# A change to a kernel

A Trainium2 kernel in Tile. Each change is traced through the code before it is run; then its result is given, and at the end why.

## The inputs

From the reference program:

~~~python
D_MODEL = 1024
BATCH = 1
SEQ = 128
DEPTH = 2
DEC_BATCH = 1
DEC_SEQ = 512
PAST_LEN = 128
GRID_W = 64
N_MIXERS = 2
N_ATTN_LAYERS = (DEPTH + 1) // 2
N_REC_LAYERS = DEPTH // 2
N_HEADS = 16
N_KV_HEADS = 4
HEAD_DIM = D_MODEL // N_HEADS
AXIS_DIM = HEAD_DIM // 2
ATTN_WIDTH = N_HEADS * HEAD_DIM
KV_WIDTH = N_KV_HEADS * HEAD_DIM
Q_BLOCK = 128
ROPE_THETA = 10000.0
REC_EXPAND = 128
N_REC_HEADS = D_MODEL // REC_EXPAND
REC_DK = REC_EXPAND
REC_DV = D_MODEL // N_REC_HEADS
REC_KEY_WIDTH = N_REC_HEADS * REC_DK
REC_VAL_WIDTH = N_REC_HEADS * REC_DV
CHUNK = 16
NORM_EPS = 1e-6
LN_EPS = 1e-5
DEEPNORM_ALPHA = (2.0 * DEPTH) ** 0.25
DEEPNORM_BETA = (8.0 * DEPTH) ** -0.25
kernel_name = "hybrid_gqa_hgrn2_diffusion_step"
_drawn_inputs = setup_inputs
def setup_inputs(seed: int = 0) -> dict:
    key = jax.random.key(seed)
    ks = jax.random.split(key, 20)
    f32 = jnp.float32
    attn_in_w = 2 * ATTN_WIDTH + 2 * KV_WIDTH
    rec_in_w = 3 * REC_KEY_WIDTH + 2 * REC_VAL_WIDTH
    return {
        'x_prompt': jax.random.normal(ks[0], (BATCH, SEQ, D_MODEL), f32),
        'x_sample': jax.random.normal(ks[1], (DEC_BATCH, DEC_SEQ, D_MODEL), f32),
        'cache_k': jax.random.normal(ks[2], (DEC_BATCH, N_ATTN_LAYERS, PAST_LEN, N_KV_HEADS, HEAD_DIM), f32),
        'cache_v': jax.random.normal(ks[3], (DEC_BATCH, N_ATTN_LAYERS, PAST_LEN, N_KV_HEADS, HEAD_DIM), f32),
        'state_rec': 0.5 * jax.random.normal(ks[4], (DEC_BATCH, N_REC_LAYERS, 2, N_REC_HEADS, REC_DK, REC_DV), f32),
        'c': jax.random.normal(ks[5], (DEC_BATCH, D_MODEL), f32),
        'c_ctx': jax.random.normal(ks[6], (D_MODEL,), f32),
        'ada_w': 0.3 * D_MODEL ** -0.5 * jax.random.normal(ks[7], (DEPTH, D_MODEL, 3 * D_MODEL), f32),
        'ada_b': 0.02 * jax.random.normal(ks[8], (DEPTH, 3 * D_MODEL), f32),
        'attn_w_in': D_MODEL ** -0.5 * jax.random.normal(ks[9], (N_ATTN_LAYERS, D_MODEL, attn_in_w), f32),
        'attn_q_gain': 1.0 + 0.05 * jax.random.normal(ks[10], (N_ATTN_LAYERS, HEAD_DIM), f32),
        'attn_k_gain': 1.0 + 0.05 * jax.random.normal(ks[11], (N_ATTN_LAYERS, HEAD_DIM), f32),
        'attn_w_out': DEEPNORM_BETA * ATTN_WIDTH ** -0.5 * jax.random.normal(ks[12], (N_ATTN_LAYERS, ATTN_WIDTH, D_MODEL), f32),
        'rec_w_in': D_MODEL ** -0.5 * jax.random.normal(ks[13], (N_REC_LAYERS, D_MODEL, rec_in_w), f32),
        'rec_lower_bounds': 0.1 * jax.random.normal(ks[14], (DEPTH, 2, REC_KEY_WIDTH), f32),
        'rec_norm_gain': 1.0 + 0.05 * jax.random.normal(ks[15], (N_REC_LAYERS, REC_DV), f32),
        'rec_w_out': DEEPNORM_BETA * REC_VAL_WIDTH ** -0.5 * jax.random.normal(ks[16], (N_REC_LAYERS, REC_VAL_WIDTH, D_MODEL), f32),
        'ln_gain': 1.0 + 0.05 * jax.random.normal(ks[17], (DEPTH, D_MODEL), f32),
        'ln_bias': 0.02 * jax.random.normal(ks[18], (DEPTH, D_MODEL), f32),
    }
def setup_inputs(seed=0):
    import zlib
    import numpy as np
    out = dict(_drawn_inputs(seed))
    spreads = {}
    factors = {'cache_k': 8.0,
     'cache_v': 8.0,
     'state_rec': 8.0,
     'attn_q_gain': 8.0,
     'attn_w_out': 5.79,
     'rec_norm_gain': 28.04}
    for name, (base, spread) in spreads.items():
        noise = np.random.default_rng([zlib.crc32(name.encode()), seed]).standard_normal(out[name].shape)
        drawn = base * np.exp(spread * noise) if base else spread * noise
        out[name] = jnp.asarray(drawn.astype(out[name].dtype))
    for name, factor in factors.items():
        out[name] = (out[name] * factor).astype(out[name].dtype)
    return out
~~~

## The kernel

This version passes the check below. Parts that the changes do not touch are left out, as marked.

~~~python
import math
from collections import deque
from contextlib import ExitStack
import numpy as np
import concourse.bass as bass
import concourse.tile as tile
from concourse import mybir
from concourse._compat import with_exitstack
F32 = mybir.dt.float32
F32R = mybir.dt.float32r
U8 = mybir.dt.uint8
AF = mybir.ActivationFunctionType
ALU = mybir.AluOpType
AX = mybir.AxisListType
P = 128
D = 1024
KT = D // P
TS = 4
TT = 5
NT = TT * P
CW = 256
NH = 16
NKV = 4
HD = 64
RH = 8
GRID_W = 64
# ... lines 27 to 43 stand in the diff
D_ST = 3.0
D_OUT = 5.5
SLIP = 1.0
def view(t, off, dims):
    base = t[:]
    return bass.AP(base.tensor, base.offset + off, [list(base.ap[0])] + [list(d) for d in dims])
class Side:
    def __init__(self, *items):
        self.items = list(items)
    def step(self):
        while self.items:
            ready = self.items[0][2:]
# ... lines 56 to 63 left out
    def until(self, name):
        while any(i[0] == name for i in self.items):
            assert self.step()
    def finish(self):
        while self.step():
            pass
def weave(main, side, ratio):
    acc = 0.0
    for _ in main:
        acc += ratio
        while acc >= 1.0:
            acc -= 1.0
            side.step()
class Lane:
    def __init__(self):
        self.t, self.due, self.gens = 0.0, 0.0, deque()
    def add(self, gen):
# ... lines 81 to 96 left out
    def finish(self, left=0):
        while len(self.gens) > left:
            self.step()
def drain(gen):
    for _ in gen:
        pass
@with_exitstack
def hybrid_step(ctx: ExitStack, tc: tile.TileContext, a: dict, o: dict):
# ... lines 105 to 109 left out
    tiny = ctx.enter_context(pool("tiny", 4))
    rawp = ctx.enter_context(pool("rawp", 3))
# ... lines 112 to 115 left out
    def bank1(name):
        if "b1" not in pools:
            return bank2(name)[:, 0, :]
        return pools["b1"].tile([P, 512], F32, tag="b1", name=name)
    class Phase:
        def __init__(self, n2, n1):
            self.st = ExitStack()
            if n2:
                pools["b2"] = self.st.enter_context(pool("b2", n2, space=PSUM))
            pools.pop("b1", None)
            if n1:
                pools["b1"] = self.st.enter_context(pool("b1", n1, space=PSUM))
# ... lines 128 to 149 left out
    def rsqrt(out, in_, scale, eps):
        n = in_.shape[-1]
        t = tiny.tile([P, NKV * TT], F32, tag="rs", name="rs_t")
        nc.vector.tensor_scalar(t[:, :n], in_, scale, eps, ALU.mult, ALU.add)
        nc.gpsimd.tensor_tensor(out, t[:, :n], mhalf[:, :n], ALU.pow)
    ahead = deque()
    order = deque()
# ... lines 157 to 169 left out
                raw = (raw0 if start else rawp).tile([P, 1024], F32, tag="raw", name="raw")
# ... lines 171 to 175 left out
    def split_piece(hi, lo, src, lo_eng=None):
        pump()
        got, raw = ahead.popleft()
        assert got == src, (got, src)
        nc.scalar.copy(hi, raw)
        (lo_eng or nc.gpsimd).tensor_tensor(lo, raw, hi.bitcast(F32), ALU.subtract)
        pump()
    LEAD_LO = [(nc.gpsimd, nc.vector)[i] for i in LEAD]
    rings = []
    turn = {"whi": 0, "wlo": 0}
# ... lines 186 to 189 left out
    class Weights:
        def __init__(self, name, c, engs=None):
            self.h, self.l = [], []
            for i in range(2):
                hi = wtile([P, 1024], F32R, tag="whi", name="whi")
                lo = wtile([P, 1024], F32R, tag="wlo", name="wlo")
                split_piece(hi, lo, (name, c, i), engs and engs[i])
                self.h.append(hi[:].rearrange("p (k n) -> p k n", k=4))
                self.l.append(lo[:].rearrange("p (k n) -> p k n", k=4))
        def hi(self, k):
            return self.h[k // 4][:, k % 4, :]
        def lo(self, k):
            return self.l[k // 4][:, k % 4, :]
    def take(src):
        pump()
        got, raw = ahead.popleft()
# ... lines 206 to 213 left out
    def ada_mms(ps, layer, c, i):
        ada_part(ps, i, take((f"ada_w{layer}", c, i)))
    def ada_whole(ps, c):
        raw = take(("ada_w0", c))
        for i in range(2):
            ada_part(ps, i, raw[:, i * 1024:(i + 1) * 1024])
    def ada_row(ps, eng=nc.scalar.copy):
        row = rowp.tile([P, CW], F32, tag="row", name="row")
        eng(row, ps[:, :CW])
        return row
    def ada_out(layer, c, row):
        part, c4 = divmod(c, 4)
        lead = layer == 0 and part < 2
        ps = bank1("adaps2")
        for j in range(2):
            nc.tensor.matmul(ps[:, 2 * j:2 * j + 2], row[:, j * P:(j + 1) * P], sel, start=True, stop=True)
        src = ps[:, :4].rearrange("p (a b) -> p a b", a=2)
        first = layer * 3 * KT + (c if lead else part * KT + 2 * c4)
        bias = view(small, 18 + first, [[KT if lead else 1, 2], [0, 2]])
        if lead:
            nc.vector.tensor_tensor(shsc[0][:, :, c, :], src, bias, ALU.add)
            return None
        if part < 2:
            nc.vector.tensor_tensor(shsc[layer][:, part, 2 * c4:2 * c4 + 2, :], src, bias, ALU.add)
            return None
        gcol = gcol1[:, c4] if layer else tiny.tile([P, 2, 2], F32, tag="gc", name="gcol")[:]
        nc.vector.tensor_tensor(gcol, src, bias, ALU.add)
        return None if layer else lambda: spread(layer, c4, gcol)
    def spread(layer, c4, gcol):
        ps = bank1("gateps")
        for s in range(2):
            for j in range(2):
# ... lines 246 to 271 stand in the diff
            nc.tensor.matmul(ps[:, :320], w.hi(k)[:, c], hhi[:, k, t], start=(k == 0), stop=False)
            nc.tensor.matmul(ps[:, :320], w.hi(k)[:, c], hlo[:, k, t], start=False, stop=False)
            nc.tensor.matmul(ps[:, :320], w.lo(k)[:, c], hhi[:, k, t], start=False, stop=(k == KT - 1))
    def tok_gen(out, w, tt, hhi, hlo):
        t = slice(tt * P, (tt + 1) * P)
        for k in range(KT):
            nc.tensor.matmul(out, hhi[:, k, t], w.hi(k), start=(k == 0), stop=False)
            nc.tensor.matmul(out, hhi[:, k, t], w.lo(k), start=False, stop=False)
            nc.tensor.matmul(out, hlo[:, k, t], w.hi(k), start=False, stop=(k == KT - 1))
            if k % 4 == 3:
                yield
    def halves(t):
        return t.rearrange("p (a b) -> p a b", a=2)
    xd = [a["xs"][tt * P:(tt + 1) * P, :] for tt in range(TS)] + [a["xp"]]
    x1d = [dram.tile([P, D], F32, name=f"x1d{tt}") for tt in range(TT)]
    x1a = [dram.tile([P, D], F32, name=f"x1a{tt}") for tt in range(TT)]
    yd = [o["ys"][tt * P:(tt + 1) * P, :] for tt in range(TS)] + [o["yp"]]
    def pieces(name, c, n=2):
        return [(name, c, i) for i in range(n)]
# ... lines 291 to 308 stand in the diff
    gate = [None, None]
    left = ctx.enter_context(ExitStack())
    right = ctx.enter_context(ExitStack())
    def lpool(name, bufs):
        return left.enter_context(pool(name, bufs))
    def rpool(name, bufs):
        return right.enter_context(pool(name, bufs, side="right"))
    hp = lpool("hp", 1)
    hhi = hp.tile([P, KT, NT], F32R, tag="hhi", name="hhi")
    hlo = hp.tile([P, KT, NT], F32R, tag="hlo", name="hlo")
    gsp = lpool("gsp", 1)
    h32 = gsp.tile([P, KT, NT], F32, tag="gs", name="h32")
    gate[0] = gsp.tile([P, 2, D], F32, tag="gate", name="gate0")
    qtab = rpool("qtab", 1)
    cosq = qtab.tile([P, TS, HD], F32, name="cosq")
    sinq = qtab.tile([P, TS, HD], F32, name="sinq")
    gains = qtab.tile([P, 2, HD], F32, name="gains")
    qg, kg = gains[:, 0], gains[:, 1]
# ... lines 327 to 329 left out
    prep = pq.enter_context(pool("prep", 1))
    wb = ExitStack()
    wpb = wb.enter_context(pool("wpb", 2))
# ... lines 333 to 337 left out
    def bank_any(name):
# ... lines 339 to 344 left out
        return pop[0].tile([P, 512], F32, tag="po", name=name)[:] if n == 2 else bank1(name)[:]
# ... lines 346 to 350 left out
    with pool("xin", 1) as xin:
        rope = xin.tile([P, 2, TS, HD], F32, name="rope")
# ... lines 353 to 377 left out
        def kv_split(i):
            hi = wtile([P, 1024], F32R, tag="whi", name="kvhi")
            lo = wtile([P, 1024], F32R, tag="wlo", name="kvlo")
            split_piece(hi, lo, ("attn_kv", 0, i), LEAD_LO[i % 2])
            wkv.append((hi, lo))
        def kv_mms(ft, tts=range(TT)):
            hi, lo = (w[:, ft % 2 * 512:(ft % 2 + 1) * 512] for w in wkv[ft // 2])
# ... lines 385 to 391 left out
        for ft in range(KT):
# ... lines 393 to 396 left out
            row = ada_row(ps, nc.vector.tensor_copy)
# ... lines 398 to 408 left out
    gs = gsp.tile([P, KT, NT], F32, tag="gs", name="gs")
# ... lines 410 to 418 left out
    def load_values(c):
        vrep[c] = kvp.tile([P, 24, HD], F32, tag="vrep", name="vrep", bufs=2)
        for i in range(4):
            nc.gpsimd.dma_start(vrep[c][32 * i:32 * i + 32], vd[c].rearrange("s (j p) d -> p (s j) d", j=4))
    UNITS = ((0, 2), (2, 2), (4, 1))
    def heads4(t, n):
        return t.rearrange("p (n h d) -> p n h d", n=n, h=4)
    def squares(ps, n, ss):
        w = n * CW
        sq = prep.tile([P, 2 * CW], F32, tag="sq", name="sq")
        nc.scalar.activation(sq[:, :w], ps[:, :w], AF.Square)
        nc.vector.tensor_reduce(ss, view(sq, 0, [[HD, 4 * n], [1, HD]]), AX.X, ALU.add)
    def rms_stat(ps, n):
        ss = tiny.tile([P, 8], F32, tag="ss", name="ss")
        squares(ps, n, ss[:, :4 * n])
        rstd = tiny.tile([P, 8], F32, tag="rstd", name="rstd")
        rsqrt(rstd[:, :4 * n], ss[:, :4 * n], 1.0 / HD, NORM_EPS)
# ... lines 436 to 447 stand in the diff
        if tt0 == TS:
# ... lines 449 to 459 stand in the diff
        return r
    def split_k(r, n, col):
        s2 = prep.tile([P, 1024], F32R, tag="s2", name="s2", bufs=2)
        sl = rtab.tile([P, 2 * CW], F32R, tag="sl", name="sl", bufs=2)
        nc.scalar.copy(view(s2, 0, [[P, 4 * n], [HD, 2], [1, HD]]), view(r, 0, [[HD, 4 * n], [0, 2], [1, HD]]))
        nc.vector.tensor_tensor(view(sl, 0, [[HD, 4 * n], [1, HD]]), view(r, 0, [[HD, 4 * n], [1, HD]]),
                                view(s2, 0, [[P, 4 * n], [1, HD]]).bitcast(F32), ALU.subtract)
        def back():
            for i in range(n):
                ps, ps2 = bank_any("kps"), bank_any("kps2")
                pr, pr2 = ps.bitcast(F32R), ps2.bitcast(F32R)
                for kv in range(NKV):
                    s = i * 512 + kv * P
                    nc.tensor.transpose(pr[:, kv * P:(kv + 1) * P], s2[:, s:s + P], identr)
                for j in range(2):
                    s = i * CW + j * P
                    nc.tensor.transpose(pr2[:, j * P:(j + 1) * P], sl[:, s:s + P], identr)
                c = slice(col + i * P, col + (i + 1) * P)
                nc.scalar.copy(kk[:, :, c], ps.rearrange("p (a b) -> p a b", a=NKV))
                for e in range(2):
# ... lines 480 to 491 stand in the diff
            for h in range(4):
                s = i * 512 + h * P
                nc.tensor.transpose(pr[:, h * P:(h + 1) * P], s2[:, s:s + P], identr)
# ... lines 495 to 529 stand in the diff
        pst.close()
        pools["b2"] = ph.st.enter_context(pool("b2", 2, space=PSUM))
        pop.append(ph.st.enter_context(pool("pop", 1, space=PSUM)))
    pop = []
    def lead_in(att):
        backs = deque()
        ws = {0: first_w}
        def settle():
            while backs:
                backs.popleft()()
        rk = rtab.tile([P, NKV * TT], F32, name="rk")
        def k_stats():
            ss = rtab.tile([P, NKV * TT], F32, name="ssk")
            for tt0, m in UNITS:
                t = kr[tt0] = rtab.tile([P, m * CW], F32, tag=f"kr{tt0}", name="kr")
# ... lines 545 to 555 left out
        def k_rope(n):
            tt0, m = UNITS[n]
# ... lines 558 to 560 left out
        def k_split(n):
            tt0, m = UNITS[n]
# ... lines 563 to 569 left out
        def q_stats():
            ss = rtab.tile([P, NKV * TT], F32, name="ssq")
# ... lines 572 to 574 left out
        def q_job(n):
            tt0, m = UNITS[n]
            r = rope_apply(rms_apply(q0[n], m, rq, NKV * tt0), tt0, m, cosq, sinq, qg)
            back = q_split(r, tt0, m, 0, Xs[0], bank_any)
# ... lines 579 to 583 left out
        for n, (tt0, m) in enumerate(UNITS):
            ps = bank_any("pmm")
            for i in range(m):
                drain(tok_gen(ps[:, i * CW:(i + 1) * CW], w, tt0 + i, hhi, hlo))
# ... lines 588 to 598 left out
        later = [lambda n=n: q_job(n) for n in range(3)] + [lambda: backs.append(split_k(ck, 1, 0))]
# ... lines 600 to 603 left out
        for ch in range(6, 10):
            if ch < 9:
                ws[ch + 1] = Weights("attn_w_in", ch + 1, LEAD_LO)
            w = ws.pop(ch)
            for mt in range(2):
                for j, (t0, t1) in enumerate(HALVES):
                    ps = bank_any("gps")
                    feat_mms(ps, w, mt, j, hhi, hlo)
                    nc.scalar.activation(gs[:, 2 * (ch - 6) + mt, t0:t1], ps[:, :320], AF.Silu)
                    step += 1
                    if step % 2 or not later:
                        settle()
                    if step % 2 and later:
                        later.pop(0)()
                    if step > 16 - EARLY:
                        next(att)
    def score_mms(out, X, c, h, t0, k0, k1):
        nc.tensor.matmul(out, X[:, h, t0:t0 + P], kk[:, c, k0:k1], start=True, stop=False)
# ... lines 622 to 637 stand in the diff
    nprob = [-1]
    def prob_tile(name):
        ring = [p for p, n in probs for _ in range(n)]
        nprob[0] += 1
        p = ring[nprob[0] % len(ring)]
        return p.tile([P, NT], F32, tag="p", name=name, bufs=dict(probs)[p])
    def prompt_unit(c):
        st = {}
        def front():
            X = Xs[c]
            psc = bank2("pscp")
            for h in range(4):
                score_mms(psc[:, 0, h * P:(h + 1) * P], X, c, h, TS * P, 640, 768)
            nm = tiny.tile([P, 4], F32, tag="nm", name="nmp")
            nc.vector.tensor_reduce(nm, psc[:, 0, :].rearrange("p (a b) -> p a b", a=4), AX.X, ALU.max, negate=True)
            p = st["p"] = prob_tile("pp")
            su = tiny.tile([P, 4], F32, tag="su", name="sup")
            for h in range(4):
                nc.scalar.activation(p[:, h * P:(h + 1) * P], psc[:, 0, h * P:(h + 1) * P], AF.Exp,
                                     bias=nm[:, h:h + 1], accum_out=su[:, h:h + 1])
            def scale():
                rs = tiny.tile([P, 4], F32, tag="rc", name="rcp")
# ... lines 660 to 670 stand in the diff
                for e in range(2):
                    for i in range(4):
                        r = slice(32 * i, 32 * i + 32)
                        t = T[r, :512].rearrange("p (a e j q) -> p e j a q", a=2, e=2, j=4)[:, e, j]
                        out = pots[i][e * HD:(e + 1) * HD, P:P + HD].rearrange("p (a q) -> p a q", a=2)
                        nc.tensor.matmul(out, vrep[c][r, 20 + j, :], t, start=(j == 0), stop=(j == 3))
        def gated(pots):
            for i in range(4):
# ... lines 679 to 686 stand in the diff
            score_mms(sc[:, n, :320], Xs[c], c, h, a * P, k0, k1)
        nm = tiny.tile([P, 4], F32, tag="nm", name="nm")
        nc.vector.tensor_reduce(nm[:, 0:1], sc[:, :, :320], AX.XY, ALU.max, negate=True)
        p = prob_tile("p")
        su = tiny.tile([P, 4], F32, tag="su", name="su")
        nc.scalar.activation(halves(p[:]), sc[:, :, :320], AF.Exp, bias=nm[:, 0:1], accum_out=su[:, 0:1])
        def scale():
            rs = tiny.tile([P, 4], F32, tag="rc", name="rc")
            nc.vector.reciprocal(rs[:, 0:1], su[:, 0:1])
            nc.gpsimd.tensor_scalar(p, p, rs[:, 0:1], 1.0, ALU.mult, ALU.mult)
        def trans():
# ... lines 698 to 705 stand in the diff
            for j in range(20):
                for e in range(2):
                    for i in range(4):
                        r = slice(32 * i, 32 * i + 32)
                        out = pots[i][e * HD:(e + 1) * HD, :P].rearrange("p (a q) -> p a q", a=TS)
                        nc.tensor.matmul(out, vrep[c][r, j, :], T[e][r, :, 32 * j:32 * j + 32],
                                         start=(j == 0), stop=(j == 19))
            if prompt:
                prompt[0](pots)
        for i in range(4):
            gt = view(gs, (2 * c + pr) * NT + 32 * i, [[P, TS], [1, 32]])
# ... lines 717 to 749 stand in the diff
    sm = rpool("sm", 4)
    probs.append((sm, 1))
    xq.append(rpool("xq1", 1))
    lbr = const.tile([P, 2, 2, RH], F32, name="lbr")
    tc.keep_in_program_order(nc.scalar.dma_start(lbr, a["lb"]))
    lbt = const.tile([P, 2, RH], F32, name="lbt")
    omlb = const.tile([P, 2, RH], F32, name="omlb")
    mx = const.tile([P, 2, RH], F32, name="mx")
    nc.vector.tensor_tensor(mx, lbr[:, 0], lbr[:, 1], ALU.max)
    for i in range(2):
        nc.vector.tensor_tensor(lbr[:, i], lbr[:, i], mx, ALU.subtract)
    nc.scalar.activation(lbr, lbr, AF.Exp)
    nc.vector.tensor_tensor(mx, lbr[:, 0], lbr[:, 1], ALU.add)
    nc.vector.reciprocal(mx, mx)
    for i in range(2):
        nc.vector.tensor_tensor(lbr[:, i], lbr[:, i], mx, ALU.mult)
    nc.vector.tensor_tensor(lbt, lbr[:, 0], lbr[:, 1], ALU.add)
# ... lines 767 to 804 stand in the diff
    rings[:] = [wr]
    ph = Phase(4, 0)
    h1p = rpool("h1p", 1)
    h1lo = h1p.tile([P, KT, NT], F32R, tag="h1lo", name="h1lo")
    cs = ExitStack()
    lnp = cs.enter_context(pool("lnp", 1, side="right"))
    wob = cs.enter_context(pool("wob", 1, side="right"))
    def out_mms(ps, tt, nh, ghi, glo, ks=range(KT)):
        t = slice(tt * P, (tt + 1) * P)
        for k in ks:
            hi, lo = wo[nh, k // 2]
            nc.tensor.matmul(ps[:, nh, :], ghi[:, k, t], hi[:, k % 2, :], start=(k == 0), stop=False)
            nc.tensor.matmul(ps[:, nh, :], ghi[:, k, t], lo[:, k % 2, :], start=False, stop=False)
            nc.tensor.matmul(ps[:, nh, :], glo[:, k, t], hi[:, k % 2, :], start=False, stop=(k == KT - 1))
    class Norm:
        def __init__(self, layer, tt, ps=None):
            self.layer, self.tt = layer, tt
            self.ps = bank2("outp") if ps is None else ps
            if layer == 0:
                self.x = lnp.tile([P, D], F32, tag="x", name="x", bufs=2)
                nc.scalar.dma_start(self.x, xd[tt])
            else:
                self.x = resid.pop(tt)
            self.y = lnp.tile([P, D], F32, tag="y", name="y", bufs=2)
            self.st = tiny.tile([P, 2, 6], F32, tag="st", name="st")
        def half(self, nh):
            s = slice(nh * 512, (nh + 1) * 512)
            y = self.y[:, s]
            g = gate[self.layer][:, 1 if self.tt == TS else 0, s]
            nc.vector.tensor_tensor(y, self.ps[:, nh, :], g, ALU.mult)
            nc.vector.scalar_tensor_tensor(y, self.x[:, s], ALPHA, y, ALU.mult, ALU.add)
            nc.vector.bn_stats(self.st[:, nh, :], y)
        def finish(self):
            x, y = self.x, self.y
            mv = tiny.tile([P, 2], F32, tag="mv", name="mv")
            nc.vector.bn_aggr(mv, self.st[:].rearrange("p a b -> p (a b)"))
            rt = tiny.tile([P, 8], F32, tag="rstd", name="rstdl")
            rstd = rt[:, 0:1]
            rsqrt(rstd, mv[:, 1:2], 1.0, LN_EPS)
            for nh in range(2):
                s = slice(nh * 512, (nh + 1) * 512)
                if self.layer == 0:
                    nc.vector.tensor_scalar(y[:, s], y[:, s], mv[:, 0:1], rstd, ALU.subtract, ALU.mult)
                else:
                    nc.vector.scalar_tensor_tensor(x[:, s], y[:, s], mv[:, 0:1], lng[:, s], ALU.subtract, ALU.mult)
                    nc.vector.scalar_tensor_tensor(x[:, s], x[:, s], rstd, lnb[:, s], ALU.mult, ALU.add)
# ... lines 851 to 857 stand in the diff
    nc.scalar.dma_start(lnc, a["ln_c0"])
    modA = h1p.tile([P, KT, 2], F32, name="modA")
    modB = h1p.tile([P, KT, 2], F32, name="modB")
    nc.vector.tensor_tensor(modA, shsc[1][:, 1], view(lnc, 0, [[1, KT], [0, 2]]), ALU.mult)
    nc.vector.tensor_tensor(modB, shsc[1][:, 1], view(lnc, KT, [[1, KT], [0, 2]]), ALU.mult)
    nc.vector.tensor_tensor(modB, modB, shsc[1][:, 0], ALU.add)
    def h1_tile(tt, y):
        s = 1 if tt == TS else 0
# ... lines 866 to 868 left out
        t = slice(tt * P, (tt + 1) * P)
        for nh in range(2):
            h = lnp.tile([P, 512], F32, tag="h", name="h1", bufs=2)
# ... lines 872 to 884 left out
    def proj_gen(h, H, first):
        loc, wvg = {}, []
        def tiles():
            H["A"] = g2.tile([P, 4 * NT], F32, tag="A", name="A")
            H["T"] = g2.tile([P, 2 * NT], F32, tag="T", name="T")
# ... lines 890 to 892 left out
        def load(i, spare=None):
            if spare is None:
                hi = wr.tile([P, 1024], F32R, tag="whi", name="rhi")[:]
                lo = wr.tile([P, 1024], F32R, tag="wlo", name="rlo")[:]
            else:
                w = spare.tile([P, 2, 1024], F32R, tag="gate" if spare is gsp else "A", name="wspare")
                hi, lo = w[:, 0, :], w[:, 1, :]
# ... lines 900 to 907 left out
        def vg_mms(tt):
# ... lines 909 to 912 left out
            for k in range(KT):
                hi, lo = (w[:, k % 4, :] for w in wvg[k // 4])
# ... lines 915 to 919 left out
        def mms(i, j):
            ps, hi, lo = loc[i]
            t = slice(*HALVES[j])
            for k in range(KT):
                nc.tensor.matmul(ps[:, j, :320], hi[:, k, :], h1hi[:, k, t], start=(k == 0), stop=False)
                nc.tensor.matmul(ps[:, j, :320], hi[:, k, :], h1lo[:, k, t], start=False, stop=False)
                nc.tensor.matmul(ps[:, j, :320], lo[:, k, :], h1hi[:, k, t], start=False, stop=(k == KT - 1))
                if k % 4 == 3:
                    yield 1.6
# ... lines 929 to 938 left out
        def evac(i):
            pv = loc[i][0][:, :, :320]
            A, T, q = H["A"], H["T"], loc["q"]
# ... lines 942 to 951 left out
            s2 = g1.tile([P, NT], F32, tag="s2", name="s2")
# ... lines 953 to 963 left out
        for tt in range(TS):
# ... lines 965 to 980 left out
    H = {}
    first = proj_gen(0, H, True)
    next(first)
    norms = {}
    for tt, nh in ((0, 0), (1, 0), (0, 1), (1, 1), (2, 0), (2, 1), (3, 0), (3, 1), (4, 0), (4, 1)):
# ... lines 986 to 995 left out
    for _ in range(7):
# ... lines 997 to 1001 left out
    ghi = hp.tile([P, KT, NT], F32R, tag="hhi", name="ghi")
    glo = hp.tile([P, KT, NT], F32R, tag="hlo", name="glo")
# ... lines 1004 to 1013 left out
    def gla_gen(h, H):
        A, T, v, g = H["A"], H["T"], H["v"], H["g"]
# ... lines 1016 to 1108 left out
        on = g1.tile([P, NT], F32, tag="on", name="on")
        ss = tiny.tile([P, 8], F32, tag="ss", name="sso")
# ... lines 1111 to 1113 left out
        rstd = tiny.tile([P, 8], F32, tag="rstd", name="rstdo")
# ... lines 1115 to 1128 left out
    class Residual:
        def __init__(self):
            self.todo = deque((n, tt) for n in range(4) for tt in range(TT))
            self.live = []
            self.gb = None
# ... lines 1134 to 1154 left out
    for h in range(RH):
        H = {} if h else H
# ... lines 1157 to 1163 left out
    def tail_gen():
        gate[1] = g2.tile([P, 2, D], F32, tag="A", name="gate1")
        w1 = gsp.tile([P, 2, 1024], F32R, tag="gate", name="w1")
        slots = [w1[:, i, :] for i in range(2)]
        for _ in range(2):
            slots += [wr.tile([P, 1024], F32R, tag=t, name=t)[:] for t in ("whi", "wlo")]
        for tt in range(2):
            outs[tt] = bank2("outp")
        for n, (nh, i) in enumerate(OUT1):
            if n == 3:
                w2 = gsp.tile([P, 5, 1024], F32R, tag="gs", name="w2")
                w3 = h1p.tile([P, 5, 1024], F32R, tag="h1lo", name="w3")
                slots += [t[:, i, :] for t in (w2, w3) for i in range(5)]
            hi, lo = slots[2 * n], slots[2 * n + 1]
# ... lines 1178 to 1194 left out
    for tt in range(3):
        load_resid(tt)
    side = Side(("t", tail_gen()))
# ... lines 1198 to 1206 left out
    for tt in range(TT):
        norm = Norm(1, tt, outs.get(tt))
        for nh in range(2):
# ... lines 1210 to 1220 left out
def _constants():
# ... lines 1222 to 1227 left out
    cos = np.cos(np.concatenate([ar, ar, ac, ac], axis=-1))
    sin = np.sin(np.concatenate([ar, -ar, ac, -ac], axis=-1))
    rope = np.stack([cos, sin]).astype(np.float32).reshape(2, TS, P, HD).transpose(2, 0, 1, 3)
# ... lines 1231 to 1284 left out
~~~

## The check

Each version is built for the chip and then run in the instruction-level simulator with its race detector on. The run must end, and the outputs must be finite and agree with the reference within bounds. A version can fail by a data race, a semaphore race, a deadlock, NaN or inf, wrong values, a read of memory that it has not written, or a refusal by the build. The simulator fills memory that was never written with NaN and refuses most reads of bytes that still belong to an earlier tile. Tile gives a tile its slot at its first write; tiles of one tag take their slots in the order in which the code first writes them, while other ready work may be reordered; a deadlock over slots is found when the kernel is built.

## Change 1, to the kernel above

~~~diff
--- before.py
+++ after.py
@@ -27,17 +27,13 @@
 ROPE_THETA = 10000.0
 NORM_EPS = 1e-6
 LN_EPS = 1e-5
-ADA_CUT = (4, 8, 12)
 ALPHA = 4.0 ** 0.25
 HALVES = ((0, 320), (320, 640))
 RAW_AHEAD = 2
 LEAD = (1, 1)
 RAW_START = 6
 EARLY = 2
-D_SCALE = 2
-D_TRANS = 3
 SIDE_T = 2.2
-SIDE_B = 2.0
 D_GLA = 6.0
 D_LEV = 2.3
 D_KT = 2.0
@@ -246,26 +242,6 @@
                 col = bass.AP(gcol.tensor, gcol.offset + 2 * j + s, [list(gcol.ap[0]), [0, P]])
                 nc.tensor.matmul(ps[:, (2 * s + j) * P:(2 * s + j + 1) * P], col, ident, start=True, stop=True)
         nc.vector.tensor_copy(gate[layer][:, :, c4 * CW:(c4 + 1) * CW], ps[:].rearrange("p (a b) -> p a b", a=2))
-    def ada_gen(chunks):
-        todo, last = None, None
-        for l, c in chunks:
-            ps = bank1("adaps")
-            ada_mms(ps, l, c, 0)
-            if last:
-                last()
-            last = todo and ada_out(*todo)
-            yield
-            ada_mms(ps, l, c, 1)
-            yield
-            todo = (l, c, ada_row(ps))
-        if last:
-            last()
-        if todo:
-            last = ada_out(*todo)
-            yield
-            if last:
-                last()
-                yield
     def feat_mms(ps, w, mt, j, hhi, hlo):
         c, t = slice(mt * P, (mt + 1) * P), slice(*HALVES[j])
         for k in range(KT):
@@ -291,18 +267,25 @@
     PIECES = [(nh, i) for nh in range(2) for i in range(4)]
     OUT1 = [(nh, i) for i in range(4) for nh in range(2)]
     ADA = [(0, 8 + i) for i in range(4)] + [(1, i) for i in range(12)]
-    ADA_AT = (0,) + ADA_CUT + (len(ADA),)
-    ADA_B = [ADA[ADA_AT[n]:ADA_AT[n + 1]] for n in range(4)]
+    ADA_AT = ((6, 11, 14), (0, 5, 8, 13), (0, 5, 8, 13), (0, 4, 7, 11, 14))
+    WQ_AT = (10, 11)
+    WO_AT = (5, 6)
     def ada_pieces(part):
         return [p for l, c in part for p in pieces(f"ada_w{l}", c)]
     FIRST = set()
     for c in (0, 6, 7, 8, 9):
         order.extend(pieces("attn_w_in", c))
-    for c in range(3):
-        order.extend(pieces("attn_w_in", c + 1))
-        order.extend(ada_pieces(ADA_B[c]))
-    order.extend(ada_pieces(ADA_B[3]))
-    order.extend(("attn_w_out", nh, i) for nh, i in PIECES)
+    order.extend(pieces("attn_w_in", 1))
+    todo = list(ADA)
+    for c in range(NKV):
+        for s in range(17):
+            if c < 2 and s in WQ_AT:
+                order.append(("attn_w_in", c + 2, WQ_AT.index(s)))
+            if c == 3 and s in WO_AT:
+                order.append(("attn_w_out",) + PIECES[WO_AT.index(s)])
+            if s in ADA_AT[c]:
+                order.extend(ada_pieces([todo.pop(0)]))
+    order.extend(("attn_w_out", nh, i) for nh, i in PIECES[2:])
     order.extend(("rec_w_in", h, i) for h in range(RH) for i in range(5))
     order.extend(("rec_w_out", nh, i) for nh, i in OUT1)
     rest = list(order)
@@ -436,12 +419,12 @@
         return rstd
     def rms_apply(ps, n, rstd, off=0):
         w = n * CW
-        qn = prep.tile([P, 2 * CW], F32, tag="qn", name="qn")
+        qn = prep.tile([P, 2 * CW], F32, tag="qn", name="qn", bufs=2)
         tc.keep_in_program_order(
             nc.vector.tensor_tensor(view(qn, 0, [[HD, 4 * n], [1, HD]]), ps[:, :w].rearrange("p (h d) -> p h d", d=HD),
                                     view(rstd, off, [[1, 4 * n], [0, HD]]), ALU.mult))
         return qn
-    def rope_apply(qn, tt0, n, cos, sin, g, r=None):
+    def rope_apply(qn, tt0, n, cos, sin, g, r=None, eng=nc.vector):
         w = n * CW
         if r is None:
             r = prep.tile([P, 2 * CW], F32, tag="r", name="r")
@@ -449,11 +432,11 @@
             nc.vector.tensor_tensor(view(r, 0, [[HD, 4 * n], [1, HD]]), view(qn, 0, [[HD, 4 * n], [1, HD]]),
                                     view(g, 0, [[0, 4 * n], [1, HD]]), ALU.mult)
             return r
-        u = prep.tile([P, 2 * CW], F32, tag="u", name="u")
-        nc.vector.tensor_tensor(heads4(u[:, :w], n), heads4(qn[:, :w], n),
-                                view(sin, tt0 * HD, [[HD, n], [0, 4], [1, HD]]), ALU.mult)
-        nc.vector.tensor_tensor(heads4(r[:, :w], n), heads4(qn[:, :w], n),
-                                view(cos, tt0 * HD, [[HD, n], [0, 4], [1, HD]]), ALU.mult)
+        u = prep.tile([P, 2 * CW], F32, tag="sq", name="u")
+        eng.tensor_tensor(heads4(u[:, :w], n), heads4(qn[:, :w], n),
+                          view(sin, tt0 * HD, [[HD, n], [0, 4], [1, HD]]), ALU.mult)
+        eng.tensor_tensor(heads4(r[:, :w], n), heads4(qn[:, :w], n),
+                          view(cos, tt0 * HD, [[HD, n], [0, 4], [1, HD]]), ALU.mult)
         nc.vector.tensor_tensor(view(r, 0, [[32, 8 * n], [16, 2], [1, 16]]),
                                 view(r, 0, [[32, 8 * n], [16, 2], [1, 16]]),
                                 view(u, 16, [[32, 8 * n], [-16, 2], [1, 16]]), ALU.add)
@@ -480,12 +463,12 @@
                     r = slice(HD * e, HD * (e + 1))
                     nc.vector.tensor_copy(klo[r, e::2, c], ps2[r, :2 * P].rearrange("p (a b) -> p a b", a=2))
         return back
-    def q_split(r, tt0, n, odd, X, alloc):
+    def q_split(r, tt0, n, odd, X, alloc, eng=nc.vector):
         s2 = prep.tile([P, 1024], F32R, tag="s2", name="qs2", bufs=2)
         rv = view(r, 0, [[HD, 4 * n], [1, HD]])
         hv = view(s2, HD * odd, [[P, 4 * n], [1, HD]])
         nc.scalar.copy(hv, rv)
-        nc.vector.tensor_tensor(view(s2, HD * (1 - odd), [[P, 4 * n], [1, HD]]), rv, hv.bitcast(F32), ALU.subtract)
+        eng.tensor_tensor(view(s2, HD * (1 - odd), [[P, 4 * n], [1, HD]]), rv, hv.bitcast(F32), ALU.subtract)
         def back(i):
             pt = alloc("qps")
             pr = pt[:].bitcast(F32R)
@@ -495,35 +478,52 @@
             c0 = (tt0 + i) * P
             nc.scalar.copy(X[:, :, c0:c0 + P], pt[:].rearrange("p (a b) -> p a b", a=4))
         return back
-    def tok_unit(w, tt0, n, name):
-        ps = bank1(name)
-        for i in range(n):
-            yield from tok_gen(ps[:, i * CW:(i + 1) * CW], w, tt0 + i, hhi, hlo)
-        return ps
-    def q_gen(c, X):
-        w = Weights("attn_w_in", c, (nc.vector, nc.vector))
-        yield
-        yield
-        pend = None
-        for tt0, n in UNITS:
-            ps = yield from tok_unit(w, tt0, n, "qmm")
-            rstd = rms_stat(ps, n)
-            yield
-            if pend:
-                for i in range(pend[1]):
-                    pend[0](i)
-                    yield
-            else:
-                yield
-            yield
-            qn = rms_apply(ps, n, rstd)
-            r = rope_apply(qn, tt0, n, cosq, sinq, qg)
-            yield
-            pend = (q_split(r, tt0, n, c % 2, X, bank1), n)
-        yield
-        for i in range(pend[1]):
-            pend[0](i)
-            yield
+    class QProj:
+        def __init__(self, c):
+            self.c, self.w, self.ps, self.qn, self.sq, self.st, self.back = c, [], {}, {}, {}, {}, {}
+        def weight(self, i):
+            hi = wpb.tile([P, 1024], F32R, tag="whi", name="whi")
+            lo = wpb.tile([P, 1024], F32R, tag="wlo", name="wlo")
+            split_piece(hi, lo, ("attn_w_in", self.c, i), (nc.gpsimd, nc.vector)[i])
+            self.w.append([t[:].rearrange("p (k n) -> p k n", k=4) for t in (hi, lo)])
+        def half(self, tt, hf):
+            if hf == 0:
+                self.ps[tt] = bank1("qmm")
+            out, t = self.ps[tt][:, :CW], slice(tt * P, (tt + 1) * P)
+            hi, lo = self.w[hf]
+            for k in range(4):
+                f = 4 * hf + k
+                nc.tensor.matmul(out, hhi[:, f, t], hi[:, k, :], start=(f == 0), stop=False)
+                nc.tensor.matmul(out, hhi[:, f, t], lo[:, k, :], start=False, stop=False)
+                nc.tensor.matmul(out, hlo[:, f, t], hi[:, k, :], start=False, stop=(f == KT - 1))
+        def copy(self, tt):
+            u, i = divmod(tt, 2)
+            if i == 0:
+                self.qn[u] = prep.tile([P, 2 * CW], F32, tag="qn", name="qn", bufs=2)
+            nc.scalar.copy(self.qn[u][:, i * CW:(i + 1) * CW], self.ps.pop(tt)[:, :CW])
+        def square(self, u):
+            w = UNITS[u][1] * CW
+            self.sq[u] = prep.tile([P, 2 * CW], F32, tag="sq", name="sq")
+            nc.scalar.activation(self.sq[u][:, :w], self.qn[u][:, :w], AF.Square)
+        def stat(self, u):
+            n = 4 * UNITS[u][1]
+            ss = tiny.tile([P, 8], F32, tag="ss", name="ss")
+            nc.vector.tensor_reduce(ss[:, :n], view(self.sq[u], 0, [[HD, n], [1, HD]]), AX.X, ALU.add)
+            self.st[u] = tiny.tile([P, 8], F32, tag="rstd", name="rstd")
+            rsqrt(self.st[u][:, :n], ss[:, :n], 1.0 / HD, NORM_EPS)
+        def norm(self, u):
+            n = 4 * UNITS[u][1]
+            qn = view(self.qn[u], 0, [[HD, n], [1, HD]])
+            nc.vector.tensor_tensor(qn, qn, view(self.st[u], 0, [[1, n], [0, HD]]), ALU.mult)
+        def rope(self, u):
+            tt0, n = UNITS[u]
+            self.st[u] = rope_apply(self.qn[u], tt0, n, cosq, sinq, qg, None, nc.gpsimd)
+        def split(self, u):
+            tt0, n = UNITS[u]
+            self.back[u] = q_split(self.st[u], tt0, n, self.c % 2, Xs[self.c], bank1, nc.gpsimd)
+        def turn(self, u):
+            for i in range(UNITS[u][1]):
+                self.back[u](i)
     xq = [rpool("xq0", 1)]
     Xs = {0: xq[0].tile([P, 4, NT], F32R, tag="X", name="X0")}
     def open_rest():
@@ -622,16 +622,13 @@
         nc.tensor.matmul(out, X[:, h, t0:t0 + P], klo[:, c, k0:k1], start=False, stop=True)
     later = []
     def defer(n, fn):
-        if n == 0:
-            fn()
-        else:
-            later.append([n, fn])
+        later.append([n, fn])
     def tick():
-        due = [f for f in later if f[0] <= 1]
-        later[:] = [f for f in later if f[0] > 1]
         for f in later:
             f[0] -= 1
-        for _, fn in due:
+        due = [f for f in later if f[0] == 0]
+        later[:] = [f for f in later if f[0]]
+        for _, fn in reversed(due):
             fn()
     sm0 = rpool("sm0", 3)
     probs = [(sm0, 3)]
@@ -660,11 +657,11 @@
                 nc.vector.reciprocal(rs, su)
                 nc.gpsimd.tensor_tensor(view(p, 0, [[P, 4], [1, P]]), view(p, 0, [[P, 4], [1, P]]),
                                         view(rs, 0, [[1, 4], [0, P]]), ALU.mult)
-            defer(D_SCALE, scale)
+            defer(2, scale)
             def trans():
                 st["T"] = sm.tile([P, 512], F32, tag="Tp", name="Tp", bufs=1)
                 nc.vector.transpose(st["T"][:, :512], p[:, :512])
-            defer(D_TRANS, trans)
+            defer(3, trans)
         def apply(pots):
             T = st["T"]
             for j in range(4):
@@ -679,8 +676,6 @@
                 gt = view(gs, 2 * c * NT + TS * P + 32 * i, [[NT, 2], [1, 32]])
                 nc.vector.tensor_tensor(gt, pots[i][:, P:P + HD].rearrange("p (a q) -> p a q", a=2), gt, ALU.mult)
         return front, apply, gated
-    front_of = [0]
-    back_of = [0]
     def sample_front(c, h, a, T):
         sc = bank2("sc")
         for n, (k0, k1) in enumerate(HALVES):
@@ -698,8 +693,8 @@
             if a == 0:
                 T[h % 2] = sm.tile([P, TS, NT], F32, tag="T", name="T", bufs=3)
             nc.vector.transpose(T[h % 2][:, a, :], p)
-        defer(D_SCALE, scale)
-        defer(D_TRANS, trans)
+        defer(2, scale)
+        defer(3, trans)
     def sample_out(c, pr, T, prompt):
         with tc.high_priority():
             pots = [pop[0].tile([P, 512], F32, tag="po", name="pot")] + [bank1("pot") for _ in range(3)]
@@ -717,33 +712,108 @@
             nc.vector.tensor_tensor(gt, pots[i][:, :P].rearrange("p (a q) -> p a q", a=TS), gt, ALU.mult)
         if prompt:
             prompt[1](pots)
-    def att_gen(side):
+    def ada_item(l, c, at, plan):
+        cell = {}
+        def mms():
+            cell["ps"] = bank1("adaps")
+            for i in range(2):
+                ada_mms(cell["ps"], l, c, i)
+        def row():
+            cell["row"] = ada_row(cell["ps"])
+        def out():
+            cell["last"] = ada_out(l, c, cell["row"])
+        n = at + 3 if (at + 2) % 17 in AV_AT else at + 2
+        plan[at][2].append(mms)
+        plan[at + 1][0].append(row)
+        plan[n][2].append(out)
+        if l == 0:
+            plan[n + 1][2].append(lambda: cell["last"]())
+    AV_AT = (2, 10)
+    def make_plan():
+        plan = [([], [], []) for _ in range(17 * NKV + 8)]
+        def put(at, k, fn, *args):
+            plan[at][k].append(lambda: fn(*args))
+        for c in range(1, NKV):
+            q, b = QProj(c), 17 * (c - 1)
+            def fresh(c=c):
+                Xs[c] = xq[c % 2].tile([P, 4, NT], F32R, tag="X", name=f"X{c}")
+            if c == 1:
+                for i in range(2):
+                    put(2, 1, q.weight, i)
+                halves = {0: (3, 3), 1: (4, 4), 2: (5, 6), 3: (7, 8), 4: (9, 9)}
+                first = {0: 6, 1: 10, 2: 11}
+            else:
+                for i in range(2):
+                    put(b - 17 + WQ_AT[i], 1, q.weight, i)
+                halves = {0: (b - 5, b - 4), 1: (b - 3, b - 2), 2: (b + 3, b + 4), 3: (b + 5, b + 6), 4: (b + 7, b + 8)}
+                first = {0: b, 1: b + 8, 2: b + 10}
+            for tt, at in halves.items():
+                for hf in range(2):
+                    put(at[hf], 2, q.half, tt, hf)
+                put(at[1] + 1, 0, q.copy, tt)
+            for u, at in first.items():
+                put(at, 1, q.square, u)
+                put(at + 1, 1, q.stat, u)
+                put(at + 2, 1, q.norm, u)
+                put(at + 3, 1, q.rope, u)
+                if u == 0:
+                    put(at + 4, 1, fresh)
+                put(at + 4, 1, q.split, u)
+                put(at + 5, 2, q.turn, u)
+        todo = list(ADA)
         for c in range(NKV):
-            front_of[0] = c
-            side.until(f"q{c}")
-            prompt = prompt_unit(c)
-            prompt[0]()
+            for at in ADA_AT[c]:
+                ada_item(*todo.pop(0), 17 * c + at, plan)
+        b = 17 * 3
+        put(b + 4, 0, prefetch)
+        for n, at in enumerate(WO_AT):
+            put(b + at, 1, wo_piece, 0, *PIECES[n], lambda: woa[0])
+        for k in range(6):
+            put(b + 4 + k, 1, split_gs, k)
+        return plan
+    def att_gen():
+        plan = None
+        for n in range(17 * NKV):
+            c, s = divmod(n, 17)
+            if s == 0:
+                T = [{}, {}]
+            if n == 2:
+                plan = make_plan()
+            if plan:
+                for fn in plan[n][0]:
+                    fn()
+            if s == 8:
+                prompt = prompt_unit(c)
+                prompt[0]()
+            else:
+                m = s - (s > 8)
+                sample_front(c, m // 4, m % 4, T[m // 8])
             tick()
+            if plan:
+                for fn in plan[n][1]:
+                    fn()
+            if s in AV_AT:
+                if s == AV_AT[1]:
+                    sample_out(c, 0, T[0], None)
+                elif c:
+                    sample_out(c - 1, 1, last[0], last[1])
+                    if c < 3:
+                        load_values(c + 1)
+            if s == 16:
+                last = (T[1], prompt[1:])
+            if plan:
+                for fn in plan[n][2]:
+                    fn()
             yield
-            for pr in range(2):
-                T = {}
-                for h in (2 * pr, 2 * pr + 1):
-                    for a in range(TS):
-                        sample_front(c, h, a, T)
-                        tick()
-                        yield
-                def out(c=c, pr=pr, T=T, prompt=prompt):
-                    sample_out(c, pr, T, None if pr else prompt[1:])
-                    if pr:
-                        back_of[0] = c + 1
-                        if c < 2:
-                            load_values(c + 2)
-                defer(D_TRANS + 1, out)
-        while later:
+        for n in range(17 * NKV, len(plan)):
             tick()
-            yield
-    side = Side()
-    att = att_gen(side)
+            for k in range(3):
+                for fn in plan[n][k]:
+                    fn()
+            if n == 17 * NKV + 2:
+                sample_out(3, 1, *last)
+        assert not later
+    att = att_gen()
     lead_in(att)
     wa.close()
     rings[:] = [wpb]
@@ -767,38 +837,30 @@
     nc.vector.tensor_tensor(lbt, lbt, lbr[:, 0], ALU.subtract)
     nc.vector.tensor_scalar(omlb, lbt, -1.0, 1.0, ALU.mult, ALU.add)
     wo = {}
+    def wo_piece(layer, nh, i, wpool):
+        hi = wpool().tile([P, 1024], F32R, tag=f"wohi{nh}{i}", name="wohi")
+        lo = wpool().tile([P, 1024], F32R, tag=f"wolo{nh}{i}", name="wolo")
+        wo[nh, i] = tuple(t[:].rearrange("p (k n) -> p k n", k=2) for t in (hi, lo))
+        split_piece(hi, lo, ("attn_w_out" if layer == 0 else "rec_w_out", nh, i), (nc.gpsimd, nc.vector)[i % 2])
     def wo_gen(layer, pieces, wpool):
         for nh, i in pieces:
-            hi = wpool.tile([P, 1024], F32R, tag=f"wohi{nh}{i}", name="wohi")
-            lo = wpool.tile([P, 1024], F32R, tag=f"wolo{nh}{i}", name="wolo")
-            wo[nh, i] = tuple(t[:].rearrange("p (k n) -> p k n", k=2) for t in (hi, lo))
-            split_piece(hi, lo, ("attn_w_out" if layer == 0 else "rec_w_out", nh, i), (nc.gpsimd, nc.vector)[i % 2])
+            wo_piece(layer, nh, i, lambda: wpool)
             yield
     def split_act(dst_hi, dst_lo, src, eng=None):
         nc.scalar.copy(dst_hi, src)
         (eng or nc.vector).tensor_tensor(dst_lo, src, dst_hi.bitcast(F32), ALU.subtract)
-    def split_gs(ks):
-        for k in ks:
-            split_act(hhi[:, k, :], hlo[:, k, :], gs[:, k, :], nc.gpsimd)
-            yield
+    def split_gs(k):
+        split_act(hhi[:, k, :], hlo[:, k, :], gs[:, k, :], nc.gpsimd)
     ws = ExitStack()
     woa, wr = [], []
-    def prefetch_gen():
+    def prefetch():
         wb.close()
         pq.close()
         wr.append(lpool("wr", 2))
         woa.append(ws.enter_context(pool("woa", 1)))
-        yield from wo_gen(0, PIECES[:2], woa[0])
-    def q_next(c):
-        Xs[c] = xq[c % 2].tile([P, 4, NT], F32R, tag="X", name=f"X{c}")
-        yield from q_gen(c, Xs[c])
-    for c in range(1, 4):
-        side.items.append((f"q{c}", q_next(c), lambda c=c: front_of[0] >= c - 1))
-        side.items.append(("a", ada_gen(ADA_B[c - 1])))
-    side.items.append(("a", ada_gen(ADA_B[3]), lambda: front_of[0] == 3))
-    side.items += [("w", prefetch_gen()), ("s", split_gs(range(6)), lambda: back_of[0] == 3)]
-    weave(att, side, SIDE_B)
-    side.finish()
+    E = mybir.EngineType
+    with tc.manual_schedule(engines={E.PE, E.DVE, E.Activation, E.Pool}):
+        drain(att)
     ph.close()
     right.close()
     wr = wr[0]
@@ -851,7 +913,8 @@
                     (nc.sync, nc.scalar)[nh].dma_start(yd[self.tt][:, s], x[:, s])
             if self.layer == 0:
                 nc.sync.dma_start(x1d[self.tt], y)
-    drain(split_gs(range(6, 8)))
+    for k in (6, 7):
+        split_gs(k)
     h1hi = gsp.tile([P, KT, NT], F32R, tag="gs", name="h1hi")
     drain(wo_gen(0, PIECES[2:], wob))
     lnc = h1p.tile([P, 2, KT], F32, name="lnc")
~~~

### Trace

1. The diff, in order.
- Constants: `ADA_CUT`, `D_SCALE`, `D_TRANS` and `SIDE_B` go.
- `ada_gen` goes.
- `ADA_AT`, `WQ_AT` and `WO_AT` arrive, and `order` is rebuilt from them.
- `rms_apply`: tag `qn` gets `bufs=2`.
- `rope_apply`: `u` moves from tag `u` to tag `sq`; `eng` selects the engine of two products.
- `q_split`: the subtract takes `eng`.
- `q_gen` becomes class `QProj` (tags whi, wlo, qn, sq, r, s2, ss, rstd, one b1 bank per token tile).
- `defer`/`tick`: new counting, due list reversed.
- `ada_item`, `make_plan`, `att_gen`: a plan with three lists per step, 17 steps per head group.
- `wo_piece`, `split_gs` and `prefetch` become plain functions; `att` is drained under `tc.manual_schedule` for PE, DVE, Activation and Pool.

2. Does the piece order match the calls? Step 2 takes both halves of `attn_w_in` 1. In group 0, ADA is at 6, 11, 14 and WQ at 10, 11. At s=11 the weight sits in list 1 and the ada in list 2, and `order` appends the weight first. In group 3, ada is at 0, 4, 7, 11, 14 and WO at 5, 6. The ADA counts are 3+4+4+5 = 16 = len(ADA). The orders agree.

3. Does `tick` keep p alive? `front` n allocates p and defers 2 and 3. The tick in step n leaves 1 and 2; step n+1 runs scale; step n+2 runs trans. `front` n+3 needs the first of three slots, whose last reader was issued at n+2. Scale of n precedes trans of n. Reversing the due list only puts the older item's trans ahead of the newer scale or not; they are different tiles. This closes.

4. T, with 3 buffers. Sample m=7 is issued at s=7 and transposed at s=9, and `sample_out(c, 0)` is at s=10. The last sample, s=16, transposes at the next group's s=1, and its output is at s=2. At s=2 the first T of the new group is written in tick while two are live, which makes three. This fits.

5. b1 banks. `sample_out` takes three at s=2 and s=10. Group 0: tile 3 is computed at 7, 8 and copied at 9; tile 4 is computed at 9 and copied at 10 in list 0, before the output of step 10. For c=2 (b=17), tile 1 is computed at 14, 15 and copied at 16; tile 2 at 20, 21, copied at 22. The ada at s=8 is copied by `row` at 9, and `(8 + 2) % 17 in AV_AT` moves `out` to 11. No q or ada bank is live across an output.

6. qn, 2 buffers, c=1: allocated at 4 (u0), 7 (u1), 10 (u2). The last access to u0 is `rope(0)` at 6+3 = 9. Next, c=2 allocates at 14, after `rope(1)` of c=1 at 13; then at 22 after `rope(2)` at 14; then at 26 after its own `rope(0)` at 20. This closes.

7. The shared tag `sq`. The pool is `pool("prep", 1)`, and neither `square` nor `rope_apply` gives `bufs`, so there is one slot. Does every `square` tile get its `stat` before the next `rope` takes the slot?
For c=1, `first = {0: 6, 1: 10, 2: 11}`. Unit 1: square 10, stat 11, norm 12, rope 13. Unit 2: square 11, stat 12, norm 13, rope 14. At 11, `stat(1)` was put before `square(2)`. At 13, `rope(1)` follows `stat(2)` of step 12. At 14, `split(1)` precedes `rope(2)`, so the single r slot also hands over in order.

8. For c=2, b=17, `first = {0: b, 1: b + 8, 2: b + 10}` = {0: 17, 1: 25, 2: 27}. Unit 0: square 17, stat 18, norm 19, rope 20. Unit 1: square 25, stat 26, norm 27, rope 28, split 29. Unit 2: square 27, stat 28, norm 29, rope 30. At step 27, list 1 holds `norm(1)`, `square(2)`, so sq[2] takes the slot freed by `stat(1)` at 26. At step 28 the loop over `first.items()` put unit 1's functions before unit 2's, so list 1 reads `rope(1)`, then `stat(2)`.

9. At step 28, `rope(1)` does `u = prep.tile(... tag="sq", name="u")` and writes it by `eng.tensor_tensor`, with eng `nc.gpsimd`. The slot belongs to sq[2], whose reader is the `nc.vector.tensor_reduce(ss...)` of `stat(2)`. That has not been issued. Could VectorE reach it first? `rope_apply` ends with `nc.vector.tensor_tensor(... view(u, 16, ...), ALU.add)`, which reads u and stands before the reduce in VectorE's program order. So the Pool write of u waits for the slot, the slot waits for the VectorE reduce, the reduce stands behind the VectorE add, and the add waits for the Pool write of u.

10. Can the scheduler move the reduce forward? Before this change the engines' ready work could be reordered. Now `with tc.manual_schedule(engines={E.PE, E.DVE, E.Activation, E.Pool})` surrounds `drain(att)`, and both engines of the cycle are in its set, so code order stands. The Trainium skill's ScalarE/VectorE/GpSimdE queues are strict FIFO (PSUM page), so the chip offers no way past the add either. The cycle is closed. It recurs for c=3 at b=34, step 45.

11. Remaining places. The `prefetch` at 55 closes `wb` and `pq`; the last `turn` is at 34+15 = 49, so no prep tile is in use. `split_gs(0..5)` runs at 55 to 60, touching groups 0 to 2 of gs; `sample_out(2, 1)` comes at 53. The Pool operands of `rope` and `q_split` are SBUF tiles, as the Trainium skill requires by barring GpSimd from PSUM.

12. Weighing: the orders of pieces, banks, T, p and qn hold. The one-slot tag `sq` at step 28 has a writer ahead of the reader that frees it, with both engines held to program order. This needs no special timing and should be met at build time, before any race or value can show. The forecast is a slot deadlock between `rope(1)` and `stat(2)` of the second projection.

Verdict before the run: it deadlocks (chance of passing: 6 in 100).

### Result

The version deadlocked.

~~~text
DeadlockException: Deadlock detected!
Tile raw_2956 (needed by I-2957, InstDMACopy from kernel.py::167) is waiting for a slot of tag 'raw' (without tag= or offset=, a tile's tag is its name) of pool 'rawp' (bufs=3); all of that tag's slots are held by raw_2626, raw_2674, raw_2874.
Tile u_2860 (needed by I-2861, InstTensorTensor from kernel.py::436) is waiting for a slot of tag 'sq' of pool 'prep' (bufs=1); all of that tag's slots are held by sq_2668.
If the tiles on a line above must be live at the same time, raise bufs= for their tag or give some of them another tag.
  line 1342, in kernel: with tile.TileContext(nc) as tc:
~~~

## Trying a fix

Step 9 found it: `u_2860`, wanted by I-2861, is the Pool product's tile in `rope(1)`, and `sq_2668` is unit 2's square. The line on `raw_2956` is likely a consequence. Unit 2's statistic must precede `rope(1)`; `b + 10` sets both second-projection and third-projection cycles.

~~~diff
--- before.py
+++ after.py
@@ -747,5 +747,5 @@
                     put(b - 17 + WQ_AT[i], 1, q.weight, i)
                 halves = {0: (b - 5, b - 4), 1: (b - 3, b - 2), 2: (b + 3, b + 4), 3: (b + 5, b + 6), 4: (b + 7, b + 8)}
-                first = {0: b, 1: b + 8, 2: b + 10}
+                first = {0: b, 1: b + 8, 2: b + 9}
             for tt, at in halves.items():
                 for hf in range(2):
~~~

`copy(4)` stands in list 0 of b+9, so `square(2)` may follow there, after `stat(1)`. `stat(2)` is then at b+10, `rope(1)` at b+11, and `split(1)` precedes `rope(2)` at b+12. The two s2 slots suffice, and unit 2's turn at b+14 meets no `sample_out`. The spacing matches the first projection. A hidden fault in the long manual schedule, or a race, remains the main risk; passing is more likely than not. Chance of passing: 77 in 100.

The patched version passed the check.

The run confirms that drawing unit 2's chain one step earlier removes the slot cycle, and no second fault showed; the patched version was not run on a chip. The patch cures the fault for the check. It gives up no part of the change: `sq` stays shared, and both GpSimd products and the manual schedule remain. One line serves c=2 and c=3; c=1 already had its order.

## Why change 1 failed

A tile gets its slot of a one-slot tag only when the last reader of the earlier tile is done, so that reader must not stand behind work that needs the new tile. The rule on held slots comes from the message; that the listed engines keep code order is inferred from the `tc.manual_schedule` call, whose body is not printed, and fits the results. Before the change `u` had its own tag, and these calls stood outside any `tc.manual_schedule`.

On a chip. The build stops while the instructions are being ordered, so no program exists and nothing reaches a chip.

The trace in hindsight. The forecast was right. Steps 8 and 9 decided it.

Step 1 says that `ADA_AT` arrives; the name was already there and only gets new contents and a new use.

Recounted, these numbers hold: 16 ada items, step 28, step 45 for c=3, last turn 49, `prefetch` at 55. In the patched version the last turn is at 48, still before `prefetch`.

Step 3's "first of three slots" is short by one for most of the run: `probs.append((sm, 1))` stands before the drain and makes the ring four tiles, so only the steps drawn inside `lead_in` see three. The conclusion that p stays alive holds. Step 3 also leaves the due order open with "or not": reversed, the newer scale runs before the older trans, on different tiles. Step 8's lists leave out `weight` of c=3 at 27 and 28, which does not touch `sq`.

Step 10's claim that `manual_schedule` holds code order was a reading of the builder's behaviour. The results fit it.

To carry over. When a tile is moved onto a one-slot tag shared with another producer under a manual schedule, list the functions in code order, within each step and across steps. Check that the reader freeing the slot does not wait, through its engine's order or through data from another engine, for any instruction that needs the slot's next tile. With more slots the same check applies to the tile whose slot is reused.
